# A change to a kernel

A Trainium2 kernel in raw Bass. Each change is traced through the code before it is run; then its result is given, and at the end why.

## The inputs

From the reference program:

~~~python
D_MODEL = 2048
BATCH = 1
SEQ = 256
DEPTH = 1
MLA_HEADS = 8
MLA_NOPE = 128
MLA_ROPE = 64
MLA_V = 128
KV_RANK = 512
ROPE_THETA = 10000.0
MLA_WIDTH = MLA_HEADS * MLA_V
DIFF_HEADS = 8
DIFF_QK = 64
DIFF_V = 2 * DIFF_QK
DIFF_WIDTH = DIFF_HEADS * DIFF_V
Q_BLOCK = 128
EPS = 1e-6
NEG_INF = -1e30
SPLITS = (
    MLA_HEADS * (MLA_NOPE + MLA_ROPE),
    KV_RANK,
    MLA_ROPE,
    DIFF_HEADS * 2 * DIFF_QK,
    DIFF_HEADS * 2 * DIFF_QK,
    DIFF_WIDTH,
    MLA_WIDTH,
    DIFF_WIDTH,
    D_MODEL,
    D_MODEL,
)
IN_WIDTH = sum(SPLITS)
kernel_name = "hybrid_mla_diffattn_gated_block"
_drawn_inputs = setup_inputs
def setup_inputs(seed: int = 0) -> dict:
    key = jax.random.key(seed)
    ks = jax.random.split(key, 20)
    f32 = jnp.float32
    def w(k, shape, fan_in, mult=1.0):
        return jax.random.normal(k, shape, f32) * (mult * fan_in ** -0.5)
    def gain(k, shape):
        return 1.0 + 0.02 * jax.random.normal(k, shape, f32)
    x = jax.random.normal(ks[0], (BATCH, SEQ, D_MODEL), f32)
    c = jax.random.normal(ks[1], (BATCH, D_MODEL), f32)
    positions = jnp.broadcast_to(jnp.arange(SEQ, dtype=jnp.int32)[None, :], (BATCH, SEQ))
    return {
        "x": x,
        "c": c,
        "positions": positions,
        "w_ada": w(ks[2], (DEPTH, D_MODEL, 3 * D_MODEL), D_MODEL, 0.2),
        "b_ada": 0.01 * jax.random.normal(ks[3], (DEPTH, 3 * D_MODEL), f32),
        "g_pre": gain(ks[4], (DEPTH, D_MODEL)),
        "w_in": w(ks[5], (DEPTH, D_MODEL, IN_WIDTH), D_MODEL),
        "g_kv": gain(ks[6], (DEPTH, KV_RANK)),
        "w_ukv": w(ks[7], (DEPTH, KV_RANK, MLA_HEADS * (MLA_NOPE + MLA_V)), KV_RANK),
        "lambda_q1": 0.1 * jax.random.normal(ks[8], (DEPTH, DIFF_QK), f32),
        "lambda_k1": 0.1 * jax.random.normal(ks[9], (DEPTH, DIFF_QK), f32),
        "lambda_q2": 0.1 * jax.random.normal(ks[10], (DEPTH, DIFF_QK), f32),
        "lambda_k2": 0.1 * jax.random.normal(ks[11], (DEPTH, DIFF_QK), f32),
        "g_subln": gain(ks[12], (DEPTH, DIFF_V)),
        "w_o_mla": w(ks[13], (DEPTH, MLA_WIDTH, D_MODEL), MLA_WIDTH),
        "w_o_diff": w(ks[14], (DEPTH, DIFF_WIDTH, D_MODEL), DIFF_WIDTH),
        "w_out": w(ks[15], (DEPTH, D_MODEL, D_MODEL), D_MODEL),
        "g_post": gain(ks[16], (DEPTH, D_MODEL)),
    }
def setup_inputs(seed=0):
    import zlib
    import numpy as np
    out = dict(_drawn_inputs(seed))
    spreads = {}
    factors = {'b_ada': 4.638,
     'g_pre': 8.0,
     'g_kv': 8.0,
     'lambda_q1': 3.606,
     'lambda_k1': 193.784,
     'lambda_q2': 200.0,
     'g_subln': 143.095,
     'g_post': 80.458,
     'lambda_k2': 3.066}
    for name, (base, spread) in spreads.items():
        noise = np.random.default_rng([zlib.crc32(name.encode()), seed]).standard_normal(out[name].shape)
        drawn = base * np.exp(spread * noise) if base else spread * noise
        out[name] = __import__('jax').numpy.asarray(drawn.astype(out[name].dtype))
    for name, factor in factors.items():
        out[name] = (out[name] * factor).astype(out[name].dtype)
    return out
~~~

## The kernel

This version passes the check below. Parts that the changes do not touch are left out, as marked.

~~~python
from contextlib import ExitStack
import math
import concourse.bass as bass
from concourse import mybir
F32 = mybir.dt.float32
F32R = mybir.dt.float32r
BF16 = mybir.dt.bfloat16
I32 = mybir.dt.int32
ALU = mybir.AluOpType
ACT = mybir.ActivationFunctionType
AX_X = mybir.AxisListType.X
P = 128
D = 2048
SEQ = 256
TOK = SEQ // P
KT = D // P
CH = 512
HEADS = 8
NOPE = 128
ROPE = 64
HALF = ROPE // 2
QH = NOPE + ROPE
RANK = 512
# ... lines 24 to 26 left out
MLA_SCALE = (NOPE + ROPE) ** -0.5
DIFF_SCALE = DQK ** -0.5
LAMBDA_INIT = 0.8 - 0.6 * math.exp(-0.3 * 0)
SLOPES = [2.0 ** (-8.0 * (h + 1) / HEADS) for h in range(HEADS)]
ROPE_FREQ = [10000.0 ** (-i / HALF) for i in range(HALF)]
RING = 4
PIECE = 1024
KEYS = P + SEQ
C_Q, C_CKV, C_KR = 0, 1536, 2048
C_QD, C_KD, C_VD, C_GM, C_GD, C_MM, C_MD = 2112, 3136, 4160, 5184, 6208, 7232, 9280
V_SHIFT, V_SCALE, V_GPRE, V_C, V_GKV, V_GSUB = 0, 16, 32, 48, 64, 68
NVEC = 69
# ... lines 39 to 43 left out
def make_jobs():
# ... lines 45 to 48 left out
    for n in range(4):
        jobs += [("mm", n), ("wom", n)]
    for n in range(4):
# ... lines 52 to 66 stand in the diff
OUT_PARTS = [(t, part) for t in range(TOK) for part in (slice(0, D // 4), slice(D // 4, D // 2), slice(D // 2, D))]
LAST_GROUP = 3
PIECES_OF = {"kr": 1, "ukv": 2, "wom": 4, "wod": 4}
def hybrid_block(nc, x, c, positions, w_ada, b_ada, g_pre, w_in, g_kv, w_ukv,
                 lambda_q1, lambda_k1, lambda_q2, lambda_k2, g_subln,
                 w_o_mla, w_o_diff, w_out, g_post, out):
    pieces = []
# ... lines 74 to 93 stand in the diff
        done = EARLY_PAIRS.get((kind, n), 0)
        m = PIECES_OF.get(kind, KT // 2) - done
# ... lines 96 to 117 left out
    with ExitStack() as ctx:
        KB = 1024
        at = [16512]
        def room(size):
            at[0] += size
            return at[0] - size
        def sb(name, shape, dt, offset=None):
            size = 4 if dt != BF16 else 2
            for s in shape[1:]:
                size *= s
# ... lines 128 to 133 stand in the diff
        r_h_hi, r_h_lo, r_o_hi, r_o_lo = room(16 * KB), room(16 * KB), room(16 * KB), room(16 * KB)
        r_a, r_b, r_c = room(32 * KB), room(24 * KB), room(16 * KB)
        h_hi = sb("h_hi", [P, KT, SEQ], F32R, r_h_hi)
        h_lo = sb("h_lo", [P, KT, SEQ], F32R, r_h_lo)
        yg = sb("yg", [P, TOK, D], F32, r_h_hi)
# ... lines 139 to 145 stand in the diff
        rot_a = sb("rot_a", [P, HEADS, HALF], F32, r_o_hi + 6 * KB)
        rot_b = sb("rot_b", [P, HEADS, HALF], F32, r_o_hi + 7 * KB)
# ... lines 148 to 153 left out
        v_mla = sb("v_mla", [P, TOK, HEADS, NOPE], F32, r_a + 20 * KB)
        krT_half = sb("krT_half", [P, 2, SEQ], F32, r_a + 30 * KB)
# ... lines 156 to 168 stand in the diff
        kdT = sb("kdT", [P, HEADS, SEQ], F32, r_b + 8 * KB)
        v_diff = sb("v_diff", [P, TOK, HEADS * P], F32, r_b + 16 * KB)
        ada_ring = sb("ada_ring", [P, RING, 2, 2, 2 * P], F32, r_c)
# ... lines 172 to 175 left out
        stage = sb("stage", [P, TOK, CH], F32)
        tmp = sb("tmp", [P, CH], F32)
        ada_acc = sb("ada_acc", [P, 2, CH], F32)
        r_p = room(2 * 2 * KEYS * 4 + KEYS * 4 + TOK * P * 4)
        probs = sb("probs", [P, 2, 2, KEYS], F32, r_p)
# ... lines 181 to 192 stand in the diff
        cos = sb("cos", [P, TOK, HALF], F32)
        sin = sb("sin", [P, TOK, HALF], F32)
        pos_q = sb("pos_q", [P, TOK], I32)
        pos_qf = sb("pos_qf", [P, TOK], F32)
        mod_gain = sb("mod_gain", [P, KT], F32)
        mod_shift = sb("mod_shift", [P, KT], F32)
        gain_tmp = sb("gain_tmp", [P, 2], F32)
        NR = 3 + HEADS
        R_X, R_CKV, R_HEAD, R_Y = 0, 1, 2, 2 + HEADS
        sumsq = sb("sumsq", [P, NR, TOK], F32)
        variance = sb("variance", [P, NR, TOK], F32)
        rstd = sb("rstd", [P, NR, TOK], F32)
# ... lines 205 to 211 left out
        lam_dot = sb("lam_dot", [P, 2], F32)
        lam_exp = sb("lam_exp", [P, 2], F32)
        lam = sb("lam", [P, 1], F32)
        assert at[0] <= 229368, at[0]
        ps = ctx.enter_context(nc.psum_tensor("ps", [P, 8, CH], F32))
        def sem(name):
            return ctx.enter_context(nc.semaphore(name))
        raw_in = [sem(f"raw_in{i}") for i in range(RING)]
        ada_in = [sem(f"ada_in{i}") for i in range(RING)]
# ... lines 221 to 235 stand in the diff
        lam_dots, lam_exps = sem("lam_dots"), sem("lam_exps")
# ... lines 237 to 253 left out
        y_sums, root_ready = sem("y_sums"), sem("root_ready")
# ... lines 255 to 261 stand in the diff
        dve_step, pool_step = sem("dve_step"), sem("pool_step")
# ... lines 263 to 267 left out
        def wait_acc_read(eng, a):
            if a in by_dve:
                eng.wait_ge(acc_read_dve, by_dve.index(a) + 1)
            elif pieces[start[a]][1] == "wout":
                eng.wait_ge(yg_ready, TOK * (pieces[start[a]][2] + 1))
# ... lines 273 to 276 left out
        mla_at = [(MLA0 + 4 * h, MLA0 + 4 * h + 3, MLA0 + 4 * h + 5, MLA0 + 4 * h + 7) for h in range(HEADS)]
        diff_at = [(DIFF0 + 5 * h, DIFF0 + 5 * h + 6, DIFF0 + 5 * h + 8, DIFF0 + 5 * h + 11) for h in range(HEADS)]
        G_QN, G_CKV, G_QR, G_KR, G_KN, G_D = 0, 4, 6, 8, 9, 13
# ... lines 280 to 298 stand in the diff
        gate_sum_at = [gate_end[n] + (n > 0) for n in range(4)]
        @block.sync
# ... lines 301 to 317 stand in the diff
                                 w_ada[0, 2 * q * P:2 * (q + 1) * P, col:col + 2 * P]
                                 .rearrange("(t p) n -> p t n", p=P)).then_inc(ada_in[n % RING], 16)
            def load_gate(n, i):
                k = n * (KT // 2) + i
                if k >= 2:
                    sp.wait_ge(gate_used, k - 1)
                    sp.wait_ge(gate_used_pool, k - 1)
                else:
                    sp.wait_ge(pv_done, HEADS)
# ... lines 327 to 330 left out
            def load_bias_gain(n):
# ... lines 332 to 337 left out
                sp.dma_start(bias_gain[:, 1, :], g_post[0, n * CH:(n + 1) * CH]
                             .partition_broadcast(P)).then_inc(bias_in, 16)
            for q in range(KT // 2):
                load_ada(0, q)
            for p, (a, kind, n, i, first, last) in enumerate(pieces):
                for j, q in ada_before.get(p, ()):
                    load_ada(j, q)
                if p >= RING:
                    sp.wait_ge(lo_done, p - RING + 1)
# ... lines 347 to 358 stand in the diff
                        load_bias_gain(k // (KT // 2))
                if kind == "wout" and n == 0 and i == 0:
                    sp.wait_ge(piece_used, last_piece("md", 3) + 1)
                    for t in range(TOK):
                        sp.dma_start(x_again[:, t, :], x[0, t * P:(t + 1) * P, :]).then_inc(x_again_in, 16)
            for k, (t, part) in enumerate(OUT_PARTS):
                sp.wait_ge(out_ready, k + 1)
                sp.dma_start(out[0, t * P:(t + 1) * P, part], yg[:, t, part]).then_inc(out_done, 16)
            sp.wait_ge(out_done, 16 * len(OUT_PARTS))
        @block.gpsimd
        def _(pool):
# ... lines 370 to 401 left out
            def add_odd_rows(ring, cc, fresh, used, count):
                if fresh:
                    nc.gpsimd.tensor_scalar(ada_acc[:, 1, :], ring, cc, None, ALU.mult).then_inc(used, 1)
                else:
                    products[0] += 1
                    nc.gpsimd.tensor_scalar(ring, ring, cc, None, ALU.mult).then_inc(odd_products, 1)
# ... lines 408 to 421 stand in the diff
                pool.wait_ge(head_sq, h + 1)
                nc.gpsimd.tensor_scalar(in_range[:, :], sumsq[:, k, :], SQ_LIMIT, SQ_SCALE, ALU.is_lt, ALU.mult)
                nc.gpsimd.tensor_scalar(variance[:, k, :], sumsq[:, k, :], 1.0 / P, EPS * SQ_SCALE ** 2,
                                        ALU.mult, ALU.add).then_inc(var_ready, 1)
# ... lines 426 to 428 left out
                nc.gpsimd.tensor_tensor(rstd[:, k, :], variance[:, k, :], in_range[:, :], ALU.mult).then_inc(rstd_ready, 1)
                pool.wait_ge(rstd_ready, k + 1)
# ... lines 431 to 436 stand in the diff
                             i == 0, gate_used_pool, k + 1)
            work = [(place, 0, lambda k=parts[0]: odd_gate_rows(k)) for place, parts in gate_parts_at.items()]
# ... lines 439 to 483 left out
        def copy_kr(eng):
            eng.wait_ge(kr_turned, 1)
            act.copy(kr_tok[:, :, :], ps[:, 7, 0:TOK * ROPE].rearrange("p (t n) -> p t n", t=TOK)).then_inc(kr_ready, 1)
        def act_silu(n):
            def run(eng):
# ... lines 489 to 495 stand in the diff
                               ACT.Silu).then_inc(silu_ready, 1)
# ... lines 497 to 500 left out
        def act_early(v):
            def run(eng):
                eng.wait_ge(piece_used, visit_end[v] + 1)
# ... lines 504 to 535 left out
        def act_ckv_hi(eng):
# ... lines 537 to 544 left out
            act.copy(ckv_signal[:, 0:1], cols[:, 0:1]).then_inc(tr_copied, 2)
# ... lines 546 to 551 stand in the diff
                        eng.wait_ge(pT_made, m - 1)
                    for b, (lo, hi) in enumerate(((0, P), (P, KEYS))):
                        ins = act.activation(probs[:, m % 2, 0, lo:hi], ps[:, 4, lo:hi], ACT.Exp,
                                             bias=neg_max[:, m % 2, b:b + 1], scale=MLA_SCALE,
                                             accum_out=sums[:, m % 2, b:b + 1])
                else:
                    for b, (lo, hi) in enumerate(((0, P), (P, KEYS))):
                        for w in range(2):
                            s = 2 * b + w
                            ins = act.activation(probs[:, m % 2, w, lo:hi], probs[:, m % 2, w, lo:hi], ACT.Exp,
                                                 bias=neg_max[:, m % 2, s:s + 1], scale=DIFF_SCALE,
                                                 accum_out=sums[:, m % 2, s:s + 1])
# ... lines 564 to 572 left out
        def act_o_hi(m):
            def run(eng):
                eng.wait_ge(oT_made, m + 1)
                scale = 1.0 if m < HEADS else cols[:, NVEC:NVEC + 1]
# ... lines 577 to 603 left out
        for v, visit in enumerate(VISITS):
# ... lines 605 to 612 left out
        for k, (kind, n) in enumerate((("qd", 0), ("qd", 1), ("kd", 0), ("kd", 1))):
# ... lines 614 to 628 left out
        for k, (kind, n) in enumerate((("qd", 0), ("qd", 1), ("kd", 0), ("kd", 1))):
# ... lines 630 to 660 left out
        for n in range(4):
# ... lines 662 to 699 stand in the diff
            steps[0] += 1
            ins.then_inc(dve_step, 1)
            eng.wait_ge(dve_step, steps[0])
# ... lines 703 to 715 left out
        def q_rope(t):
            def run(eng):
# ... lines 718 to 720 left out
                src = q_tok[:, t, :].rearrange("p (h d) -> p h d", d=QH)[:, :, NOPE:QH]
# ... lines 722 to 884 left out
        def dve_m_lo(n):
            def run(eng):
                eng.wait_ge(m_hi_ready, n + 1)
                dve.tensor_tensor(m_lo[:, 4 * n:4 * n + 4, :].rearrange("p (b k) s -> p b (k s)", b=2), ps[:, 4:6, :],
# ... lines 889 to 901 stand in the diff
                n, i = k // (KT // 2), k % (KT // 2)
# ... lines 903 to 909 stand in the diff
            def run(eng):
                eng.wait_ge(gate_used, (n + 1) * (KT // 2))
                eng.wait_ge(gate_used_pool, (n + 1) * (KT // 2))
                dve.tensor_tensor(ada_acc[:, 0, :], ada_acc[:, 0, :], ada_acc[:, 1, :], ALU.add).then_inc(gate_joined, 1)
# ... lines 914 to 942 left out
        for v, visit in enumerate(VISITS):
# ... lines 944 to 970 left out
        for p, parts in gate_parts_at.items():
            for k in parts:
# ... lines 973 to 997 stand in the diff
                dve.tensor_tensor(mod_shift[:, k:k + 2], ps[:, 6, 0:2], cols[:, V_SHIFT + k:V_SHIFT + k + 2], ALU.add)
                link(eng, dve.scalar_tensor_tensor(out=gain_tmp[:, 0:2], in0=ps[:, 6, 2:4], scalar=1.0,
                                                   in1=cols[:, V_SCALE + k:V_SCALE + k + 2],
# ... lines 1001 to 1022 stand in the diff
                for t in range(TOK):
                    link(eng, dve.tensor_scalar(ang[:, t * HALF:(t + 1) * HALF], freq[:, :], pos_qf[:, t:t + 1], None,
                                                ALU.mult))
                def turns(dst, src, turn):
                    link(eng, dve.tensor_scalar(dst, src, 1.0 / turn, ROUND_MAGIC, ALU.mult, ALU.add))
                    link(eng, dve.tensor_scalar(dst, dst, ROUND_MAGIC, None, ALU.subtract))
                def less(dst, k, part, src):
                    link(eng, dve.scalar_tensor_tensor(out=dst, in0=k, scalar=-part, in1=src, op0=ALU.mult, op1=ALU.add))
                turns(k_, ang, BIG_TURN)
                less(ang, k_, BIG_PARTS[0], ang)
                less(ang, k_, BIG_PARTS[1], ang)
                link(eng, dve.tensor_scalar(r_, k_, -BIG_PARTS[2], None, ALU.mult))
                link(eng, dve.tensor_tensor(s_, ang, r_, ALU.add))
                turns(k_, s_, 2.0 * math.pi)
                less(ang, k_, TURN_PARTS[0], ang)
                less(ang, k_, TURN_PARTS[1], ang)
                link(eng, dve.tensor_tensor(ang, ang, r_, ALU.add))
                less(ang, k_, TURN_PARTS[2], ang)
                link(eng, dve.tensor_scalar(s_, ang, 3.1415925, -3.1415925, ALU.min, ALU.max))
                link(eng, dve.tensor_scalar(c_, s_, -1.0, None, ALU.mult))
                link(eng, dve.tensor_tensor(c_, c_, s_, ALU.max))
                link(eng, dve.tensor_scalar(c_, c_, -1.0, math.pi / 2, ALU.mult, ALU.add))
                dve.memset(gain_tmp[:, 0:1], 0.0).then_inc(angles_ready, 1)
                eng.wait_ge(lam_ld, 64)
                link(eng, dve.tensor_tensor(lam_prod[:, 0, :], lam_in[:, 0, :], lam_in[:, 1, :], ALU.mult))
                link(eng, dve.tensor_tensor(lam_prod[:, 1, :], lam_in[:, 2, :], lam_in[:, 3, :], ALU.mult))
# ... lines 1049 to 1054 stand in the diff
                    link(eng, dve.tensor_scalar(d_, tmp[:, 0:n], pos_qf[:, t:t + 1], None, ALU.subtract))
                    link(eng, dve.tensor_scalar(n_, d_, -1.0, None, ALU.mult))
                    link(eng, dve.tensor_tensor(d_, d_, n_, ALU.max))
                for lo in (0, SEQ):
                    link(eng, dve.tensor_tensor(dist[:, lo:lo + P], dist[:, lo:lo + P], causal_far[:, :], ALU.add))
# ... lines 1060 to 1086 stand in the diff
                eng.wait_ge(yg_ready, 3 * TOK + t + 1)
                eng.wait_ge(y_root, t + 1)
                for tile, part in OUT_PARTS:
                    if tile == t:
                        dve.scalar_tensor_tensor(out=yg[:, t, part], in0=yg[:, t, part], scalar=rstd[:, R_Y, t:t + 1],
                                                 in1=x_again[:, t, part], op0=ALU.mult,
                                                 op1=ALU.add).then_inc(out_ready, 1)
        @block.tensor
# ... lines 1095 to 1115 stand in the diff
                bank = group_bank(g)
                if g == G_QN:
                    pe.wait_ge(acc_read_act, 3)
                    pe.wait_ge(early_read, len(VISITS))
                if g == G_QN + 3:
                    pe.wait_ge(kr_ready, 1)
                if g == G_QR:
                    pe.wait_ge(lo_done, PH1 + 6 + 1)
# ... lines 1124 to 1243 left out
                pe_after[gate_sum_at[n]].append(lambda n=n: gate_sum(n))
# ... lines 1245 to 1273 stand in the diff
                if kind == "wom" and n == 0 and first:
# ... lines 1275 to 1346 left out
~~~

## The check

Each version is built for the chip and then run in the instruction-level simulator with its race detector on. The run must end, and the outputs must be finite and agree with the reference within bounds. A version can fail by a data race, a semaphore race, a deadlock, NaN or inf, wrong values, a read of memory that it has not written, or a refusal by the build. The simulator fills memory that was never written with NaN and refuses most reads of bytes that still belong to an earlier tile.

## Change 1, to the kernel above

~~~diff
--- before.py
+++ after.py
@@ -52,15 +52,17 @@
         jobs += [("md", n), ("wod", n)]
     jobs += [("wout", n) for n in range(4)]
     return jobs
-VISITS = [
-    (1, ("vd", 0), (0, 1)), (1, ("vd", 1), (0, 1)),
-    (2, ("gate", 3), (0, 1, 2)), (2, ("gate", 1), (0, 1, 2)),
-    (3, ("gate", 2), (0, 1, 2, 3)), (3, ("ckv", 0), (0, 1, 2, 3)),
-    (4, ("gate", 0), (0, 1, 2, 3, 4)), (4, ("vd", 0), (2, 3, 4)),
-    (5, ("vd", 1), (2, 3, 4, 5)), (5, ("gate", 3), (3, 4, 5)),
-    (6, ("gate", 1), (3, 4, 5, 6)), (6, ("gate", 2), (4, 5, 6)),
-    (7, ("ckv", 0), (4, 5, 6, 7)), (7, ("gate", 0), (5, 6, 7)),
+PERIODS = [
+    [0, (("vd", 0), (0,)), 1, (("vd", 1), (0,)), 2, (("gate", 0), (0,))],
+    [0, (("gate", 1), (0, 1)), 1, (("gate", 2), (0, 1)), 2],
+    [(("gate", 3), (0, 1, 2)), 0, (("vd", 0), (1, 2)), 1, 2],
+    [(("ckv", 0), (0, 1, 2, 3)), 0, (("vd", 1), (1, 2, 3)), 1, 2],
+    [(("gate", 0), (1, 2, 3, 4)), 0, (("gate", 1), (2, 3, 4)), 1, 2],
+    [(("gate", 2), (2, 3, 4, 5)), 0, (("gate", 3), (3, 4, 5)), 1, 2],
+    [(("vd", 0), (3, 4, 5, 6)), 0, (("vd", 1), (4, 5, 6)), 1, 2],
+    [(("ckv", 0), (4, 5, 6, 7)), 0, (("gate", 0), (5, 6, 7)), 1, 2],
 ]
+VISITS = [(j, *step) for j, period in enumerate(PERIODS) for step in period if not isinstance(step, int)]
 EARLY_PAIRS = {}
 for _, job, pairs in VISITS:
     EARLY_PAIRS[job] = EARLY_PAIRS.get(job, 0) + len(pairs)
@@ -74,20 +76,20 @@
     start, end = {}, {}
     visit_end = []
     first_part = []
-    for j in range(KT // 2):
+    for j, period in enumerate(PERIODS):
         first_part.append([])
-        here = [v for v, visit in enumerate(VISITS) if visit[0] == j]
-        for ch in range(3):
-            if ch < len(here):
-                pairs = VISITS[here[ch]][2]
+        for step in period:
+            if isinstance(step, int):
+                first_part[j].append(len(pieces))
+                start.setdefault(step, len(pieces))
+                end[step] = len(pieces)
+                pieces.append((step, "q", step, j, j == 0, j == KT // 2 - 1))
+            else:
+                pairs = step[1]
                 for i in pairs:
                     first_part[j].append(len(pieces))
-                    pieces.append((None, "early", here[ch], i, i == pairs[0], i == pairs[-1]))
+                    pieces.append((None, "early", len(visit_end), i, i == pairs[0], i == pairs[-1]))
                 visit_end.append(len(pieces) - 1)
-            first_part[j].append(len(pieces))
-            start.setdefault(ch, len(pieces))
-            end[ch] = len(pieces)
-            pieces.append((ch, "q", ch, j, j == 0, j == KT // 2 - 1))
     PH1 = len(pieces)
     acc_of = {("q", i): i for i in range(3)}
     for a, (kind, n) in enumerate(make_jobs(), start=3):
@@ -128,6 +130,10 @@
             if offset is None:
                 offset = room((size + 31) // 32 * 32)
             return nc.alloc_sbuf_tensor_at(name, shape, dt, offset=offset)
+        cols = sb("cols", [P, NVEC + 3], F32)
+        causal = sb("causal", [P, P], F32)
+        half_rows = sb("half_rows", [P, 2], F32)
+        room(17 * KB - at[0])
         w_raw = sb("w_raw", [P, RING, PIECE], F32)
         w_hi = sb("w_hi", [P, RING, PIECE], F32R)
         w_lo = sb("w_lo", [P, RING, PIECE], F32R)
@@ -139,7 +145,7 @@
         x_again = sb("x_again", [P, TOK, D], F32, r_h_lo)
         o_hi = sb("o_hi", [P, KT, SEQ], F32R, r_o_hi)
         o_lo = sb("o_lo", [P, KT, SEQ], F32R, r_o_lo)
-        xnT = sb("xnT", [P, KT, SEQ], F32, r_o_hi)
+        xT = sb("xT", [P, KT, SEQ], F32, r_o_hi)
         x_tok = sb("x_tok", [P, TOK, D], F32, r_o_lo)
         kr_tok = sb("kr_tok", [P, TOK, ROPE], F32, r_o_hi + 4 * KB)
         kr_dup = sb("kr_dup", [P, TOK, 2 * ROPE], F32, r_o_hi + 5 * KB)
@@ -156,13 +162,15 @@
         merged = sb("merged", [P, TOK, D], F32, r_a)
         post_gain = sb("post_gain", [P, D], F32, r_a + 16 * KB)
         ckv_part = sb("ckv_part", [P, TOK, CH], F32, r_a + 24 * KB)
-        x_diag = sb("x_diag", [P, TOK, P], F32, r_a + KB)
+        root_diag = sb("root_diag", [P, TOK, P], F32, r_a + KB)
+        root_row = sb("root_row", [P, SEQ], F32, r_a + 2 * KB)
+        sq_junk = sb("sq_junk", [P, D], F32, r_a + 8 * KB)
+        ada_acc2 = sb("ada_acc2", [P, 2, CH], F32, r_a + 4 * KB)
         kr_raw = sb("kr_raw", [P, SEQ], F32, r_a + 29 * KB)
         gate_ring = sb("gate_ring", [P, 2, PIECE], F32, r_a + 24 * KB)
         q_tok = sb("q_tok", [P, TOK, HEADS * QH], F32, r_b)
         qr_tok = sb("qr_tok", [P, TOK, HEADS, ROPE], F32, r_b + 12 * KB)
         lam_in = sb("lam_in", [P, 4, DQK], F32, r_b + 20 * KB)
-        pos_row = sb("pos_row", [P, SEQ], I32, r_b + 21 * KB)
         angle = sb("angle", [P, 5, TOK * HALF], F32, r_b + 22 * KB)
         lam_prod = sb("lam_prod", [P, 2, DQK], F32, r_b + 23 * KB + 256)
         qdT = sb("qdT", [P, HEADS, SEQ], F32, r_b)
@@ -181,12 +189,11 @@
         probsT = sb("probsT", [P, KEYS], F32, r_p + 4 * KEYS * 4)
         o_gated = sb("o_gated", [P, TOK, P], F32, r_p + 5 * KEYS * 4)
         vd_part = sb("vd_part", [P, 2, TOK, CH], F32, r_p)
-        dist = sb("dist", [P, KEYS], F32)
+        r_dist = room(KEYS * 4)
+        dist = sb("dist", [P, KEYS], F32, r_dist)
+        pos_row = sb("pos_row", [P, SEQ], I32, r_dist + P * 4)
         vec_rows = sb("vec_rows", [P, P], F32, r_a)
-        cols = sb("cols", [P, NVEC + 3], F32)
         ident = sb("ident", [P, P], F32)
-        half_rows = sb("half_rows", [P, 2], F32)
-        causal = sb("causal", [P, P], F32)
         causal_far = sb("causal_far", [P, P], F32)
         ones = sb("ones", [P, P], F32)
         freq = sb("freq", [P, HALF], F32)
@@ -221,15 +228,16 @@
         gate_in = [sem(f"gate_in{i}") for i in range(2)]
         hi_done, lo_done, piece_used = sem("hi_done"), sem("lo_done"), sem("piece_used")
         x_in = [sem(f"x_in{t}") for t in range(TOK)]
-        vec_in, pos_in, lam_ld = sem("vec_in"), sem("pos_in"), sem("lam_ld")
+        vec_in, pos_in, pos_row_in, lam_ld = sem("vec_in"), sem("pos_in"), sem("pos_row_in"), sem("lam_ld")
         consts = sem("consts")
         cols_T, cols_ready = sem("cols_T"), sem("cols_ready")
-        x_sq, rstd_ready, xn_ready = sem("x_sq"), sem("rstd_ready"), sem("xn_ready")
+        x_sq, rstd_ready, diag_ready = sem("x_sq"), sem("rstd_ready"), sem("diag_ready")
+        root_spread, root_row_ready = sem("root_spread"), sem("root_row_ready")
         var_ready = sem("var_ready")
         xT_made, xT_copied = sem("xT_made"), sem("xT_copied")
         ada_used, ada_acc_ready, ada_summed, mod_ready = (
             sem("ada_used"), sem("ada_acc_ready"), sem("ada_summed"), sem("mod_ready"))
-        h_hi_ready, h_lo_ready = sem("h_hi_ready"), sem("h_lo_ready")
+        h_full_ready, h_hi_ready, h_lo_ready = sem("h_full_ready"), sem("h_hi_ready"), sem("h_lo_ready")
         acc_read_act, acc_read_dve = sem("acc_read_act"), sem("acc_read_dve")
         tr_made, tr_copied = sem("tr_made"), sem("tr_copied")
         angles_ready, cossin_ready = sem("angles_ready"), sem("cossin_ready")
@@ -255,7 +263,7 @@
         silu_ready = sem("silu_ready")
         early_read = sem("early_read")
         kr_turned, kr_ready = sem("kr_turned"), sem("kr_ready")
-        ada_used_pool, gate_used_pool = sem("ada_used_pool"), sem("gate_used_pool")
+        gate_used_pool = sem("gate_used_pool")
         gate_joined = sem("gate_joined")
         ada_odd = sem("ada_odd")
         odd_products = sem("odd_products")
@@ -280,19 +288,21 @@
         N_GROUPS = G_D + 8
         def group_bank(g):
             return 4 + g % 4 if g < G_KN else 5
-        POOL_FROM = 3
-        pool_parts = lambda j: max(0, j + 1 - POOL_FROM) * (KT // 2)
         ada_before = {}
         for j in range(KT // 2 - 1):
             own = first_part[j]
             for q in range(KT // 2):
                 ada_before.setdefault(own[1 + q * (len(own) - 1) // (KT // 2)], []).append((j + 1, q))
-        mod_after = {first_part[j][0]: j for j in range(KT // 2)}
-        h_after = {}
-        for j in range(KT // 2):
-            reads_h = min(k for k, p in enumerate(first_part[j])
-                          if pieces[p][1] == "q" or pieces[p][3] == j)
-            h_after[first_part[j][max(0, reads_h - 2)]] = j
+        sum_before = {first_part[j][-1]: j + 1 for j in range(KT // 2 - 1)}
+        sums_until = lambda p: 1 + sum(place <= p for place in sum_before)
+        mod_after = {first_part[j][0]: j for j in range(2, KT // 2)}
+        mod_after |= {0: 0, first_part[0][-1]: 1}
+        h_hi_after = {p + 1: j for p, j in mod_after.items() if j >= 2} | {2: 0, first_part[0][-1]: 1}
+        h_lo_after = {p + (j >= 2): j for p, j in mod_after.items()}
+        first_use = {}
+        for p in range(PH1):
+            first_use.setdefault(pieces[p][3], p)
+        acc_of_group = lambda j: ada_acc if j % 2 == 0 else ada_acc2
         GATE0, GATE_STEP = first_piece("mm", 0) + 5, 3
         gate_parts_at = {GATE0 + GATE_STEP * k: (k,) for k in range(4 * (KT // 2))}
         gate_end = [GATE0 + GATE_STEP * (8 * n + 7) for n in range(4)]
@@ -301,17 +311,10 @@
         def _(sp):
             for t in range(TOK):
                 sp.dma_start(x_tok[:, t, :], x[0, t * P:(t + 1) * P, :]).then_inc(x_in[t], 16)
-            sp.dma_start(vec_rows[V_C:V_C + KT, :], c[0, :].rearrange("(r n) -> r n", n=P)).then_inc(vec_in, 16)
-            for row, n, v in ((V_SHIFT, KT, b_ada[0, 0:D]), (V_SCALE, KT, b_ada[0, D:2 * D]),
-                              (V_GPRE, KT, g_pre[0, :]), (V_GKV, RANK // P, g_kv[0, :]),
-                              (V_GSUB, 1, g_subln[0, :])):
-                sp.dma_start(vec_rows[row:row + n, :], v.rearrange("(r n) -> r n", n=P)).then_inc(vec_in, 16)
             def load_ada(j, q):
                 n = j * (KT // 2) + q
                 if n >= RING:
                     sp.wait_ge(ada_used, n - RING + 1)
-                    if n - RING >= POOL_FROM * (KT // 2):
-                        sp.wait_ge(ada_used_pool, n - RING + 1 - POOL_FROM * (KT // 2))
                 for s in range(2):
                     col = s * D + j * 2 * P
                     sp.dma_start(ada_ring[:, n % RING, :, s, :],
@@ -347,12 +350,8 @@
                 dst = w_raw[:, p % RING, :]
                 dst = dst.rearrange("p (t n) -> p t n", n=ROPE if kind == "kr" else CH)
                 sp.dma_start(dst, piece_source(kind, n, i)).then_inc(raw_in[p % RING], 16)
-                if p == 0:
-                    sp.dma_start(pos_row[:, :], positions[0, :].partition_broadcast(P)).then_inc(pos_in, 16)
-                    with nc.allow_non_contiguous_dma(reason="256 positions, once"):
-                        sp.dma_start(pos_q[:, :], positions[0, :].rearrange("(t p) -> p t", p=P)).then_inc(pos_in, 16)
-                    for k, v in enumerate((lambda_q1, lambda_k1, lambda_q2, lambda_k2)):
-                        sp.dma_start(lam_in[:, k, :], v[0, :].partition_broadcast(P)).then_inc(lam_ld, 16)
+                if p == 8:
+                    sp.dma_start(pos_row[:, :], positions[0, :].partition_broadcast(P)).then_inc(pos_row_in, 16)
                 for k in gate_parts_at.get(p + 1, ()):
                     load_gate(k // (KT // 2), k % (KT // 2))
                     if k % (KT // 2) == 4:
@@ -408,14 +407,6 @@
                     pool.wait_ge(odd_products, products[0])
                     pool.wait_ge(used, count - 1)
                     nc.gpsimd.tensor_tensor(ada_acc[:, 1, :], ada_acc[:, 1, :], ring, ALU.add).then_inc(used, 1)
-            pool.wait_ge(cols_ready, 1)
-            for n in range(POOL_FROM * (KT // 2), (KT // 2) ** 2):
-                j, q = n // (KT // 2), n % (KT // 2)
-                if q == 0 and j >= 1:
-                    pool.wait_ge(ada_summed, j)
-                pool.wait_ge(ada_in[n % RING], 32 * (n // RING + 1))
-                add_odd_rows(ada_ring[:, n % RING, 1, :, :].rearrange("p s n -> p (s n)"),
-                             cols[:, V_C + 2 * q + 1:V_C + 2 * q + 2], q == 0, ada_used_pool, n + 1 - POOL_FROM * (KT // 2))
             inverse_root(R_CKV, ckv_sq, 1, RANK)
             def head_root(h):
                 k = R_HEAD + h
@@ -431,6 +422,8 @@
             def odd_gate_rows(k):
                 n, i = k // (KT // 2), k % (KT // 2)
                 pool.wait_ge(gate_in[k % 2], 16 * (k // 2 + 1))
+                if k == 0:
+                    pool.wait_ge(ada_summed, KT // 2)
                 if i == 0 and n >= 1:
                     pool.wait_ge(gate_summed, n)
                 add_odd_rows(gate_ring[:, k % 2, CH:2 * CH], cols[:, V_C + 2 * i + 1:V_C + 2 * i + 2],
@@ -489,7 +482,6 @@
                 if n == 0:
                     eng.wait_ge(early_read, len(VISITS))
                     eng.wait_ge(ada_used, (KT // 2) ** 2)
-                    eng.wait_ge(ada_used_pool, pool_parts(KT // 2 - 1))
                 else:
                     eng.wait_ge(acc_read_dve, dve_reads("gate", n))
                 act.activation(silu_gate[:, n // 2, :, n % 2 * CH:(n % 2 + 1) * CH], gate_part_sum[:, n, :, :],
@@ -546,6 +538,9 @@
         ckv_signal = sb("ckv_signal", [P, 1], F32)
         def act_exps(m):
             def run(eng):
+                if m == 0:
+                    eng.wait_ge(lam_dots, 1)
+                    act.activation(lam_exp[:, :], lam_dot[:, :], ACT.Exp).then_inc(lam_exps, 1)
                 eng.wait_ge(max_ready, m + 1)
                 if m < HEADS:
                     if m >= 2:
@@ -662,38 +657,49 @@
             act_after[merge_at[n] + 4].append(act_m_hi(n))
         @block.scalar
         def _(eng):
-            eng.wait_ge(x_in[0], 16)
-            act.activation(xnT[:, 0:KT // 2, :].rearrange("p k s -> p (k s)"), x_tok[:, 0, :], ACT.Square,
-                           accum_out=sumsq[:, R_X, 0:1]).then_inc(x_sq, 1)
-            eng.wait_ge(x_sq, TOK)
-            eng.wait_ge(cols_T, 1)
-            act.copy(cols[:, 0:NVEC], ps[:, 7, 0:NVEC]).then_inc(cols_ready, 1)
+            with nc.allow_non_contiguous_dma(reason="256 positions, once"):
+                eng.dma_start(pos_q[:, :], positions[0, :].rearrange("(t p) -> p t", p=P)).then_inc(pos_in, 16)
+            eng.dma_start(vec_rows[V_C:V_C + KT, :], c[0, :].rearrange("(r n) -> r n", n=P)).then_inc(vec_in, 16)
+            for row, n, v in ((V_SHIFT, KT, b_ada[0, 0:D]), (V_SCALE, KT, b_ada[0, D:2 * D]),
+                              (V_GPRE, KT, g_pre[0, :]), (V_GKV, RANK // P, g_kv[0, :]),
+                              (V_GSUB, 1, g_subln[0, :])):
+                eng.dma_start(vec_rows[row:row + n, :], v.rearrange("(r n) -> r n", n=P)).then_inc(vec_in, 16)
+            for k, v in enumerate((lambda_q1, lambda_k1, lambda_q2, lambda_k2)):
+                eng.dma_start(lam_in[:, k, :], v[0, :].partition_broadcast(P)).then_inc(lam_ld, 16)
+            for t in range(TOK):
+                eng.wait_ge(x_in[t], 16)
+                if t:
+                    eng.wait_ge(x_sq, t)
+                act.activation(sq_junk[:, :], x_tok[:, t, :], ACT.Square, accum_out=sumsq[:, R_X, t:t + 1]).then_inc(x_sq, 1)
+                if t == 0:
+                    eng.wait_ge(cols_T, 1)
+                    act.copy(cols[:, 0:NVEC], ps[:, 7, 0:NVEC]).then_inc(cols_ready, 1)
             for g in range(KT // 2):
                 eng.wait_ge(xT_made, g + 1)
-                act.copy(xnT[:, 2 * g:2 * g + 2, :], ps[:, 6 + g % 2, :]).then_inc(xT_copied, 1)
+                t, k = g // 4, g % 4 * 4
+                act.copy(xT[:, k:k + 4, t * P:(t + 1) * P],
+                         ps[:, g % 6, :].rearrange("p (k n) -> p k n", k=4)).then_inc(xT_copied, 1)
+            eng.wait_ge(root_spread, 1)
+            act.copy(root_row[:, :], ps[:, 7, 0:SEQ]).then_inc(root_row_ready, 1)
+            eng.wait_ge(angles_ready, 1)
+            act.activation(sin[:, :, :].rearrange("p t i -> p (t i)"), angle[:, 3, :], ACT.Sin)
+            act.activation(cos[:, :, :].rearrange("p t i -> p (t i)"), angle[:, 4, :], ACT.Sin).then_inc(cossin_ready, 1)
             def make_h_hi(j):
-                eng.wait_ge(mod_ready, j + 1)
+                eng.wait_ge(h_full_ready, j + 1)
                 for b in range(2):
                     k = 2 * j + b
-                    ins = act.activation(h_hi[:, k, :], xnT[:, k, :], ACT.Identity,
-                                         bias=mod_shift[:, k:k + 1], scale=mod_gain[:, k:k + 1])
+                    ins = act.activation(h_hi[:, k, :], stage[:, 0, b * SEQ:(b + 1) * SEQ], ACT.Identity,
+                                         bias=mod_shift[:, k:k + 1])
                 ins.then_inc(h_hi_ready, 1)
-            eng.wait_ge(xT_copied, KT // 2)
             for p, (a, kind, n, i, first, last) in enumerate(pieces):
                 eng.wait_ge(raw_in[p % RING], 16 * (p // RING + 1))
                 if p >= RING:
                     eng.wait_ge(piece_used, p - RING + 1)
                 act.copy(w_hi[:, p % RING, :], w_raw[:, p % RING, :]).then_inc(hi_done, 1)
-                if p == first_part[3][5]:
-                    eng.wait_ge(angles_ready, 1)
-                    act.activation(sin[:, :, :].rearrange("p t i -> p (t i)"), angle[:, 3, :], ACT.Sin)
-                    act.activation(cos[:, :, :].rearrange("p t i -> p (t i)"), angle[:, 4, :], ACT.Sin).then_inc(cossin_ready, 1)
-                    eng.wait_ge(lam_dots, 1)
-                    act.activation(lam_exp[:, :], lam_dot[:, :], ACT.Exp).then_inc(lam_exps, 1)
                 for work in act_after[p]:
                     work(eng)
-                if p in h_after:
-                    make_h_hi(h_after[p])
+                if p in h_hi_after:
+                    make_h_hi(h_hi_after[p])
         dve = nc.vector
         steps = [0]
         def link(eng, ins):
@@ -889,13 +895,12 @@
                                   m_hi[:, 4 * n:4 * n + 4, :].rearrange("p (b k) s -> p b (k s)", b=2).bitcast(F32),
                                   ALU.subtract).then_inc(m_lo_ready, 1)
             return run
-        def add_rows(eng, src, cc, t, fresh, last, signal):
+        def add_rows(eng, acc, src, cc, fresh, last, signal):
             if fresh:
-                ins = dve.tensor_scalar(ada_acc[:, t, :], src, cc, None, ALU.mult)
+                ins = dve.tensor_scalar(acc, src, cc, None, ALU.mult)
             else:
                 eng.wait_ge(*last)
-                ins = dve.scalar_tensor_tensor(out=ada_acc[:, t, :], in0=src, scalar=cc, in1=ada_acc[:, t, :],
-                                               op0=ALU.mult, op1=ALU.add)
+                ins = dve.scalar_tensor_tensor(out=acc, in0=src, scalar=cc, in1=acc, op0=ALU.mult, op1=ALU.add)
             ins.then_inc(signal, 1)
         def gate_part(k):
             def run(eng):
@@ -903,7 +908,9 @@
                 eng.wait_ge(gate_in[k % 2], 16 * (k // 2 + 1))
                 if i == 0 and n >= 1:
                     eng.wait_ge(gate_summed, n)
-                add_rows(eng, gate_ring[:, k % 2, 0:CH], cols[:, V_C + 2 * i:V_C + 2 * i + 1], 0, i == 0,
+                if k == 0:
+                    eng.wait_ge(ada_summed, KT // 2)
+                add_rows(eng, ada_acc[:, 0, :], gate_ring[:, k % 2, 0:CH], cols[:, V_C + 2 * i:V_C + 2 * i + 1], i == 0,
                          (gate_used, k), gate_used)
             return run
         def join_gate(n):
@@ -973,25 +980,16 @@
                 dve_after[p].append(gate_part(k))
         @block.vector
         def _(eng):
-            eng.wait_ge(x_in[1], 16)
-            dve.scalar_tensor_tensor(out=xnT[:, KT // 2:KT, :].rearrange("p k s -> p (k s)"), in0=x_tok[:, 1, :],
-                                     scalar=1.0, in1=x_tok[:, 1, :], op0=ALU.mult, op1=ALU.mult,
-                                     accum_out=sumsq[:, R_X, 1:2]).then_inc(x_sq, 1)
-            eng.wait_ge(cols_ready, 1)
-            link(eng, dve.tensor_scalar(cols[:, NVEC:NVEC + 1], cols[:, V_GSUB:V_GSUB + 1], 1.0 - LAMBDA_INIT, None,
-                                        ALU.mult))
             def ada_part(j, q):
                 n = j * (KT // 2) + q
-                if q == 0 and j >= 1:
-                    eng.wait_ge(ada_summed, j)
+                if q == 0 and j >= 2:
+                    eng.wait_ge(ada_summed, j - 1)
                 eng.wait_ge(ada_in[n % RING], 32 * (n // RING + 1))
-                rows = [ada_ring[:, n % RING, t, :, :].rearrange("p s n -> p (s n)") for t in range(2)]
-                cc = [cols[:, V_C + 2 * q + t:V_C + 2 * q + t + 1] for t in range(2)]
-                if j < POOL_FROM:
-                    add_rows(eng, rows[1], cc[1], 1, q == 0, (ada_odd, n), ada_odd)
-                    add_rows(eng, rows[0], cc[0], 0, q == 0, (ada_used, n), ada_used)
-                else:
-                    add_rows(eng, rows[0], cc[0], 0, q == 0, (ada_used, n), ada_used)
+                acc = acc_of_group(j)
+                for t, done in ((1, ada_odd), (0, ada_used)):
+                    row = ada_ring[:, n % RING, t, :, :].rearrange("p s n -> p (s n)")
+                    cc = cols[:, V_C + 2 * q + t:V_C + 2 * q + t + 1]
+                    add_rows(eng, acc[:, t, :], row, cc, q == 0, (done, n), done)
             def modulation(j):
                 eng.wait_ge(ada_summed, j + 1)
                 k = 2 * j
@@ -1001,22 +999,27 @@
                                                    op0=ALU.add, op1=ALU.add))
                 dve.tensor_tensor(mod_gain[:, k:k + 2], gain_tmp[:, 0:2], cols[:, V_GPRE + k:V_GPRE + k + 2],
                                   ALU.mult).then_inc(mod_ready, 1)
-            def make_h_lo(j):
-                eng.wait_ge(mod_ready, j + 1)
-                eng.wait_ge(xT_copied, KT // 2)
-                if j >= 1:
+            def make_h(j):
+                if j == 0:
+                    eng.wait_ge(root_row_ready, 1)
+                else:
                     eng.wait_ge(h_lo_ready, j)
                 for b in range(2):
                     k = 2 * j + b
-                    ins = dve.tensor_scalar(stage[:, 0, b * SEQ:(b + 1) * SEQ], xnT[:, k, :], mod_gain[:, k:k + 1],
-                                            mod_shift[:, k:k + 1], ALU.mult, ALU.add)
-                link(eng, ins)
+                    ins = dve.scalar_tensor_tensor(out=stage[:, 0, b * SEQ:(b + 1) * SEQ], in0=xT[:, k, :],
+                                                   scalar=mod_gain[:, k:k + 1], in1=root_row[:, :], op0=ALU.mult,
+                                                   op1=ALU.mult)
+                ins.then_inc(h_full_ready, 1)
+            def make_h_lo(j):
                 eng.wait_ge(h_hi_ready, j + 1)
-                dve.tensor_tensor(h_lo[:, 2 * j:2 * j + 2, :].rearrange("p k s -> p (k s)"), stage[:, 0, :],
-                                  h_hi[:, 2 * j:2 * j + 2, :].rearrange("p k s -> p (k s)").bitcast(F32),
-                                  ALU.subtract).then_inc(h_lo_ready, 1)
+                for b in range(2):
+                    k = 2 * j + b
+                    ins = dve.scalar_tensor_tensor(out=h_lo[:, k, :], in0=stage[:, 0, b * SEQ:(b + 1) * SEQ],
+                                                   scalar=mod_shift[:, k:k + 1], in1=h_hi[:, k, :].bitcast(F32),
+                                                   op0=ALU.add, op1=ALU.subtract)
+                ins.then_inc(h_lo_ready, 1)
             def angles():
-                eng.wait_ge(pos_in, 32)
+                eng.wait_ge(pos_in, 16)
                 eng.wait_ge(consts, 3)
                 link(eng, dve.tensor_copy(pos_qf[:, :], pos_q[:, :]))
                 ang, k_, r_, s_, c_ = (angle[:, i, :] for i in range(5))
@@ -1049,6 +1052,7 @@
                 dve.tensor_reduce(lam_dot[:, :], lam_prod[:, :, :], AX_X, ALU.add).then_inc(lam_dots, 1)
             def distances():
                 eng.wait_ge(consts, 6)
+                eng.wait_ge(pos_row_in, 16)
                 link(eng, dve.tensor_copy(tmp[:, 0:SEQ], pos_row[:, :]))
                 for lo, t, n in ((0, 0, P), (P, 1, SEQ)):
                     d_, n_ = dist[:, lo:lo + n], tmp[:, SEQ:SEQ + n]
@@ -1060,27 +1064,32 @@
                 eng.wait_ge(lam_exps, 1)
                 link(eng, dve.scalar_tensor_tensor(out=lam[:, :], in0=lam_exp[:, 0:1], scalar=LAMBDA_INIT,
                                                    in1=lam_exp[:, 1:2], op0=ALU.add, op1=ALU.subtract))
-            eng.wait_ge(rstd_ready, 1)
-            for t in range(TOK):
-                dve.tensor_scalar(x_diag[:, t, :], ident[:, :], rstd[:, R_X, t:t + 1], None, ALU.mult).then_inc(xn_ready, 1)
+            angles()
+            eng.wait_ge(cols_ready, 1)
+            link(eng, dve.tensor_scalar(cols[:, NVEC:NVEC + 1], cols[:, V_GSUB:V_GSUB + 1], 1.0 - LAMBDA_INIT, None,
+                                        ALU.mult))
             for q in range(KT // 2):
                 ada_part(0, q)
+                if q == 2:
+                    eng.wait_ge(rstd_ready, 1)
+                    for t in range(TOK):
+                        ins = dve.tensor_scalar(root_diag[:, t, :], ident[:, :], rstd[:, R_X, t:t + 1], None, ALU.mult)
+                    ins.then_inc(diag_ready, 1)
             for p, (a, kind, n, i, first, last) in enumerate(pieces):
                 for j, q in ada_before.get(p, ()):
                     ada_part(j, q)
                 eng.wait_ge(hi_done, p + 1)
                 dve.tensor_tensor(w_lo[:, p % RING, :], w_raw[:, p % RING, :],
                                   w_hi[:, p % RING, :].bitcast(F32), ALU.subtract).then_inc(lo_done, 1)
-                if p == first_part[3][1]:
-                    angles()
-                if p == first_part[4][1]:
+                if p == mla_at[1][0]:
                     distances()
                 for work in dve_after[p]:
                     work(eng)
                 if p in mod_after:
                     modulation(mod_after[p])
-                if p in h_after:
-                    make_h_lo(h_after[p])
+                    make_h(mod_after[p])
+                if p in h_lo_after:
+                    make_h_lo(h_lo_after[p])
             eng.wait_ge(x_again_in, 16 * TOK)
             for t in range(TOK):
                 y_gain(3, [t])(eng)
@@ -1095,21 +1104,17 @@
         def _(pe):
             mm = nc.tensor.matmul
             tr = nc.tensor.transpose
-            sum_before = {first_part[j][-1]: j + 1 for j in range(KT // 2 - 1)}
             def ada_sum(j):
                 pe.wait_ge(ada_used, (j + 1) * (KT // 2))
-                if pool_parts(j):
-                    pe.wait_ge(ada_used_pool, pool_parts(j))
-                if j == 0:
-                    pe.wait_ge(xT_copied, KT // 2)
-                else:
+                if j:
                     pe.wait_ge(mod_ready, j)
-                visits = sum(visit[0] < j for visit in VISITS)
-                if visits:
-                    pe.wait_ge(early_read, visits)
+                    visits = sum(end < place for end in visit_end for place, k in sum_before.items() if k == j)
+                    if visits:
+                        pe.wait_ge(early_read, visits)
+                acc = acc_of_group(j)
                 for b in range(4):
                     for t in range(2):
-                        ins = mm(ps[:, 6, b:b + 1], lhsT=ada_acc[:, t, b * P:(b + 1) * P], rhs=ones[:, 0:1],
+                        ins = mm(ps[:, 6, b:b + 1], lhsT=acc[:, t, b * P:(b + 1) * P], rhs=ones[:, 0:1],
                                  start=t == 0, stop=t == 1)
                 ins.then_inc(ada_summed, 1)
             def group(g):
@@ -1245,29 +1250,33 @@
             pe.wait_ge(consts, 2)
             pe.wait_ge(vec_in, 16 * 6)
             tr(ps[:, 7, 0:NVEC], vec_rows[0:NVEC, :], ident[0:NVEC, 0:NVEC]).then_inc(cols_T, 1)
-            pe.wait_ge(xn_ready, TOK)
             for g in range(KT // 2):
-                if g == 1:
-                    pe.wait_ge(cols_ready, 1)
-                if g >= 2:
-                    pe.wait_ge(xT_copied, g - 1)
-                for b in range(2):
-                    for t in range(TOK):
-                        k = 2 * g + b
-                        ins = mm(ps[:, 6 + g % 2, b * SEQ + t * P:b * SEQ + (t + 1) * P],
-                                 lhsT=x_tok[:, t, k * P:(k + 1) * P], rhs=x_diag[:, t, :], start=True, stop=True)
+                t, k = g // 4, g % 4 * 4
+                if g % 4 == 0:
+                    pe.wait_ge(x_in[t], 16)
+                if g >= 6:
+                    pe.wait_ge(xT_copied, g - 5)
+                for b in range(4):
+                    ins = tr(ps[:, g % 6, b * P:(b + 1) * P], x_tok[:, t, (k + b) * P:(k + b + 1) * P], ident[:, :])
                 ins.then_inc(xT_made, 1)
+            pe.wait_ge(diag_ready, 1)
+            pe.wait_ge(cols_ready, 1)
+            for t in range(TOK):
+                ins = mm(ps[:, 7, t * P:(t + 1) * P], lhsT=ones[:, :], rhs=root_diag[:, t, :], start=True, stop=True)
+            ins.then_inc(root_spread, 1)
             ada_sum(0)
             for p, (a, kind, n, i, first, last) in enumerate(pieces[:NP - LAST_GROUP]):
                 if p in sum_before:
                     ada_sum(sum_before[p])
-                if kind == "q" and n == 0:
-                    pe.wait_ge(h_lo_ready, i + 1)
-                if kind == "early":
+                if p == 0:
+                    pe.wait_ge(xT_copied, KT // 2)
+                if p < PH1 and p == first_use[i]:
                     pe.wait_ge(h_lo_ready, i + 1)
                 if kind == "early" and first:
-                    pe.wait_ge(mod_ready, VISITS[n][0] + 1)
-                    if n:
+                    pe.wait_ge(mod_ready, sums_until(p))
+                    if n == 0:
+                        pe.wait_ge(root_row_ready, 1)
+                    else:
                         pe.wait_ge(early_read, n)
                 if kind == "ukv" and n == 0 and first:
                     pe.wait_ge(ckv_lo, 2)
~~~

### Trace

1. Hunks in order.
- `PERIODS` replaces `VISITS`: 17 visits, new piece order, `first_part`, `visit_end`.
- `cols`, `causal`, `half_rows` move in front of `w_raw`, padded to 17 KB.
- `xnT` becomes `xT`. `root_diag`, `root_row`, `sq_junk`, `ada_acc2` are placed in r_a. `pos_row` moves onto `dist`.
- Semaphores: `pos_row_in`, `diag_ready`, `root_spread`, `root_row_ready`, `h_full_ready` are added; `xn_ready`, `ada_used_pool` go.
- Tables: `sum_before` moves up from the tensor block, `mod_after` is rewritten, and `h_hi_after`, `h_lo_after`, `first_use` are new.
- SP loses the small loads, which go to the scalar queue; `pos_row` loads at p == 8. Pool loses its ada loop and gains an `ada_summed` wait.
- ACT: `lam_exp` moves into `act_exps(0)`, squares go to `sq_junk`, `xT` copies use banks 0-5, and `make_h_hi` reads `stage`.
- DVE: `ada_part` does both rows; `make_h` and `make_h_lo` are split; `angles` and `distances` move.
- PE: transposes of raw x, a root spread in bank 7, and new waits for sums and visits.

2. Piece order. Period 0 gives pieces 0..5: q0, vd0, q1, vd1, q2, gate0. Period 1 gives 6 (q0), 7-8, 9, 10-11, 12. Period 2 starts at 13. Pair counts are vd0 7, vd1 7, gate0 8, gate1 5, gate2 6, gate3 6, ckv 8. Each job's pairs run upward without a gap, so `EARLY_PAIRS` is a correct resume point. Whether the readers of a visit cope with three visits lies only partly in left-out lines 504-535 and 944-970.

3. Group 0, is there a cycle? DVE at p=0 runs `modulation(0)`, `make_h(0)`, `make_h_lo(0)`, the last waiting `h_hi_ready` 1. ACT issues `make_h_hi(0)` at p=2, and p<RING needs no `piece_used`. The SP loads of p 0..3 need no `lo_done`. No cycle in the printed lines. The slot of `act_early(0)` is left out; it waits `piece_used` 2 and would have to come after ACT's p=2 work.

4. Group 1: `sum_before[5] = 1`. `ada_before` for j=0 uses own indices 1,1,2,2,3,4,4,5, so part (1,7) runs at p=5 before PE needs `ada_used` 16. Visits with end below 5 are two (ends 1, 3), so `early_read` 2. `modulation(1)` at DVE p=5 follows `dve_after[5]`. Piece 5 then waits `mod_ready` 1+1=2, which that modulation supplies. Middle trip: sum 2 at piece 12, modulation at 13, h at 14, first use of pair 2 at piece 15. Last trip: period 7 begins with ckv (4,5,6,7), whose fourth piece uses pair 7, after h at its second. These close.

5. SBUF. 16512+288+512+32=17344, padded by 64 to 17408. Adding 49152 (w), 65536 (h, o), 73728 (r_a..r_c), `stage` 4096, `tmp` 2048, `ada_acc` 4096, r_p 8704, `dist` 1536, `ident`/`causal_far`/`ones` 1536, `freq`/`cos`/`sin` 640, positions 64, modulation 160, root arrays 288, lam 96 gives 229088 of 229368. Net growth is the 64-byte pad. Lines 172-175 and 205-211 are left out, so the total stays open; 280 bytes remain for them and `ckv_signal`.

6. Do the r_a residents overlap? `vec_rows` 0-512 B, `root_diag` 1-2 KB, `root_row` 2-3 KB, `ada_acc2` 4-8 KB, `sq_junk` 8-16 KB: disjoint from each other.

7. `pos_row` occupies r_dist+512 to +1536. `distances` copies it to `tmp` through `link` before writing `dist`, and it waits `pos_row_in` 16. The overwrite is ordered.

8. Start-up counts. `vec_in`: one plus five DMAs, 96, as PE waits. `pos_in` 16 and `lam_ld` 64 match. `x_sq` rises by one per tile, and the second write of `sq_junk` waits the first. Transposes: g=6 reuses bank 0 and waits `xT_copied` 1; g=7 waits 2. Bank 7's root matmuls wait `cols_ready`, and the first visit waits `root_row_ready`. Piece 0 waits all eight `xT` copies before touching bank 0.

9. ada accumulators. `ada_part(j,0)` for j=2 waits `ada_summed` 1, so group 0's sum has read `ada_acc`. Later parts wait on `ada_odd` and `ada_used` at n. The gates wait `ada_summed` 8 on both DVE and Pool, which also covers Pool's dropped `cols_ready` wait. These are ordered.

10. DVE neighbours in `mod_after`: `modulation(mod_after[p])`, then `make_h(mod_after[p])`. The first ends with `dve.tensor_tensor(mod_gain[:, k:k + 2], ...).then_inc(mod_ready, 1)`, without `link`. The second reads `scalar=mod_gain[:, k:k + 1]`. Which wait stands between? For j=0 it is `eng.wait_ge(root_row_ready, 1)`, met by an ACT copy unrelated to `mod_gain`. For j=1 it is `eng.wait_ge(h_lo_ready, 1)`, met by group 0's subtraction, issued before `modulation(1)`. For j=7, `h_lo_ready` 7 comes from group 6. None of them implies `mod_ready` j+1. The deleted `make_h_lo` began with `eng.wait_ge(mod_ready, j + 1)`; that wait went with the block.

11. Could Vector queue order close it? The Trainium skill (VectorE, the DRAIN section) says it does not: with no semaphore between two consecutive Vector ops, a [P,1] result used as the next op's per-partition scalar was read stale. A sequencer wait already met by increments that do not depend on the preceding write gives no completion of that write. This is that pattern, at every j, b=0 being the immediate neighbour. `link` elsewhere in this block orders exactly such pairs. The access is unordered.

12. Remaining reads. `make_h_hi` waits `h_full_ready`, whose increment follows both multiplies on the in-order engine, and `mod_shift` was written earlier still. `make_h_lo` waits `h_hi_ready`, which follows `h_full_ready`, so `stage` is ordered. The next `make_h` waits `h_lo_ready` before it rewrites `stage`. Only `mod_gain` is left bare.

13. Weighing. The missing `mod_ready` wait is met at p=0, on every schedule, before any output exists, and a race detector should report it as write against read of `mod_gain`. Stale values would be a consequence and come later. Possible but unseen are the slot of `act_early(0)` and the three-visit readers. The forecast is a data race on `mod_gain`.

Verdict before the run: it fails with a data race (chance of passing: 14 in 100).

### Result

The version failed with a data race.

~~~text
RaceCondition: Single-core race (core 0)
READ(mod_gain_115) without proper synchronization with prior op WRITE(mod_gain_115) which is DVE instruction #46, but this READ is only synchronized with DVE instructions through #45.
Prior Instruction I-2478 : DVE TensorTensor wait:S[dve_step]>=23 out=[dt.float32@mod_gain_115_set:[[16, 128], [1, 2]]] in=[dt.float32@gain_tmp_117_set:[[2, 128], [1, 2]], dt.float32@cols_49_set+32:[[72, 128], [1, 2]]] op=AluOpType.mult  update:S[mod_ready]++1
Current Instruction I-2480 : DVE TensorScalarPtr wait:S[root_row_ready]>=1 out=[dt.float32@stage_97_set:[[1024, 128], [1, 256]]] in=[dt.float32@xT_61_set:[[4096, 128], [1, 256]], dt.float32@mod_gain_115_set:[[16, 128], [1, 1]], dt.float32@root_row_79_set:[[256, 128], [1, 256]]] op0=AluOpType.mult reverse0=False op1=AluOpType.mult reverse1=False apply_transpose=False is_tensor_scalar_addr=False is_scalar_tensor_tensor=True is_tensor_tensor_scan=False negate_second_output=False 
~~~

## Trying a fix

Step 10 found this fault. DVE instruction #46 is the `mod_gain` multiply that raises `mod_ready`; I-2480 is `make_h(0)`, whose `root_row_ready` wait leaves it synchronized only through #45. `make_h` has to wait for `mod_ready` at every j.

~~~diff
--- before.py
+++ after.py
@@ -1001,4 +1001,5 @@
                                   ALU.mult).then_inc(mod_ready, 1)
             def make_h(j):
+                eng.wait_ge(mod_ready, j + 1)
                 if j == 0:
                     eng.wait_ge(root_row_ready, 1)
~~~

`modulation(j)` is issued just before `make_h(j)` and brings `mod_ready` to j + 1, so the new wait covers the `mod_gain` write in all eight groups and cannot block on later Vector work. It adds no semaphore, increment or space. What remains is a fault that the early stop hid: the moved `lam_exps` handshake, the visit readers or reuse of r_a, all partly in left-out lines. A pass is more likely than not. Chance of passing: 79 in 100.

The patched version passed the check.

The pass confirms that the wait closes the race; the patched version was not run on a chip. The patch cures the fault: the Vector queue waits for the multiply whose result it reads next, as the deleted block did. It gives up no part of the change, and no overlap beyond the wait that this read needs. The printed lines show no other place with this slip. The pass also met the moved `lam_exps` handshake that the forecast feared.

## Why change 1 failed

The rule comes from the message and from the Trainium skill's VectorE page: queue order does not make a read-after-write on the Vector engine safe, so a wait or an explicit drain has to imply the producer's completion. Before the change, `eng.wait_ge(mod_ready, j + 1)` at the head of `make_h_lo` protected the unlinked write. The page's case is a `tensor_reduce` result; this producer is a `tensor_tensor`, but the pattern is the same, so a chip would likely take stale gains (not run).

The trace in hindsight. The forecast was right. Steps 10 and 11 decided it, and they hold: the message confirms the j=0 pair. The pairs of later groups were read from the code and not reached by the failing run.

Steps 2, 3 and 5 rested partly on left-out lines. The build accepted the kernel, which closes step 5's space doubt. The failing run stopped before it could test the slot of `act_early(0)` and the three-visit readers, but the patched version leaves both unchanged, so its pass closes those doubts.

The trace listed the move of `lam_exp` into `act_exps(0)` but never tested it against the `lam_exps` wait in `distances`. The patched version keeps both places, and its pass shows that the wait is met.

To carry over. When a change splits or rewrites a Vector block, list the waits that stood at its head, and for each read of what an earlier Vector instruction wrote, a [P,1] scalar among them, check that a wait or an explicit drain implies the completion of the instruction that wrote it. A wait on another engine's semaphore orders that write only where the increment itself comes after the write has completed: `h_hi_ready` does so for `mod_shift`, `root_row_ready` does not for `mod_gain`. A wait on an earlier group's step, issued before the write, does not order it.
